# A change to a kernel

A Trainium2 kernel in Tile. Each change is traced through the code before it is run; then its result is given, and at the end why.

## The inputs

From the reference program:

~~~python
D_MODEL = 1024
BATCH = 1
SEQ = 256
DEPTH = 2
DEC_BATCH = 1
DEC_SEQ = 512
PAST_LEN = 128
HEAD_DIM = 64
GRID_W = 64
NA_HEADS = 8
NA_WIN_ROWS = 8
NA_WIN_COLS = 16
NA_QCOLS = 16
NA_KCOLS = 32
GQA_Q_HEADS = 8
GQA_KV_HEADS = 2
AXIAL_THETA = 10000.0
DIFF_HEADS = 8
D_FF = 4 * D_MODEL
ROPE_THETA = 10000.0
Q_BLOCK = 128
NORM_EPS = 1e-6
QK_NORM_EPS = 1e-6
SUBLN_EPS = 1e-5
A_WIDTH = NA_HEADS * HEAD_DIM
B_Q_WIDTH = GQA_Q_HEADS * HEAD_DIM
B_KV_WIDTH = GQA_KV_HEADS * HEAD_DIM
EVEN_IN = 3 * A_WIDTH + B_Q_WIDTH + 2 * B_KV_WIDTH
EVEN_OUT = A_WIDTH + B_Q_WIDTH
EVEN_SPLITS = [A_WIDTH, 2 * A_WIDTH, 3 * A_WIDTH, 3 * A_WIDTH + B_Q_WIDTH,
               3 * A_WIDTH + B_Q_WIDTH + B_KV_WIDTH]
DIFF_WIDTH = 2 * DIFF_HEADS * HEAD_DIM
ODD_IN = 3 * DIFF_WIDTH
ODD_SPLITS = [DIFF_WIDTH, 2 * DIFF_WIDTH]
N_EVEN = (DEPTH + 1) // 2
N_ODD = DEPTH // 2
kernel_name = "hybrid_natten_gqa_diffattn_encoder"
_drawn_inputs = setup_inputs
def setup_inputs(seed: int = 0) -> dict:
    key = jax.random.key(seed)
    ks = jax.random.split(key, 24)
    f32 = jnp.float32
    def normal(k, shape, scale):
        return jax.random.normal(k, shape, dtype=f32) * scale
    def gain(k, shape):
        return 1.0 + 0.02 * jax.random.normal(k, shape, dtype=f32)
    return {
        "x_prompt": normal(ks[0], (BATCH, SEQ, D_MODEL), 1.0),
        "x_sample": normal(ks[1], (DEC_BATCH, DEC_SEQ, D_MODEL), 1.0),
        "ln_mix_e": gain(ks[2], (N_EVEN, D_MODEL)),
        "w_in_e": normal(ks[3], (N_EVEN, D_MODEL, EVEN_IN), D_MODEL ** -0.5),
        "rpb": normal(ks[4], (N_EVEN, NA_HEADS, 2 * NA_WIN_ROWS - 1, 2 * NA_WIN_COLS - 1), 0.02),
        "q_norm_b": gain(ks[5], (N_EVEN, HEAD_DIM)),
        "k_norm_b": gain(ks[6], (N_EVEN, HEAD_DIM)),
        "w_out_e": normal(ks[7], (N_EVEN, EVEN_OUT, D_MODEL), EVEN_OUT ** -0.5),
        "ln_mix_o": gain(ks[8], (N_ODD, D_MODEL)),
        "w_in_o": normal(ks[9], (N_ODD, D_MODEL, ODD_IN), D_MODEL ** -0.5),
        "lambda_q1": normal(ks[10], (N_ODD, HEAD_DIM), 0.1),
        "lambda_k1": normal(ks[11], (N_ODD, HEAD_DIM), 0.1),
        "lambda_q2": normal(ks[12], (N_ODD, HEAD_DIM), 0.1),
        "lambda_k2": normal(ks[13], (N_ODD, HEAD_DIM), 0.1),
        "subln_g": gain(ks[14], (N_ODD, 2 * HEAD_DIM)),
        "w_out_o": normal(ks[15], (N_ODD, DIFF_WIDTH, D_MODEL), DIFF_WIDTH ** -0.5),
        "ln_mlp": gain(ks[16], (DEPTH, D_MODEL)),
        "w_up": normal(ks[17], (DEPTH, D_MODEL, D_FF), D_MODEL ** -0.5),
        "w_down": normal(ks[18], (DEPTH, D_FF, D_MODEL), D_FF ** -0.5),
        "ln_f": gain(ks[19], (D_MODEL,)),
    }
def setup_inputs(seed=0):
    import zlib
    import numpy as np
    out = dict(_drawn_inputs(seed))
    spreads = {}
    factors = {'ln_mix_e': 8.0,
     'rpb': 8.0,
     'q_norm_b': 8.0,
     'k_norm_b': 8.0,
     'ln_mix_o': 5.414,
     'lambda_q1': 200.0,
     'subln_g': 134.715,
     'ln_f': 22.993,
     'lambda_q2': 64.0,
     'lambda_k2': 30.24,
     'ln_mlp': 3.363}
    for name, (base, spread) in spreads.items():
        noise = np.random.default_rng([zlib.crc32(name.encode()), seed]).standard_normal(out[name].shape)
        drawn = base * np.exp(spread * noise) if base else spread * noise
        out[name] = jnp.asarray(drawn.astype(out[name].dtype))
    for name, factor in factors.items():
        out[name] = (out[name] * factor).astype(out[name].dtype)
    return out
~~~

## The kernel

This version passes the check below.

~~~python
import math
from contextlib import ExitStack
import numpy as np
import concourse.bass as bass
import concourse.tile as tile
from concourse import mybir
from concourse.masks import make_identity
from concourse._compat import with_exitstack
F32 = mybir.dt.float32
F32R = mybir.dt.float32r
AF = mybir.ActivationFunctionType
ALU = mybir.AluOpType
AX = mybir.AxisListType
P = 128
D = 1024
KD = D // P
TS = 512
TP = 256
NT = TS + TP
TT = NT // P
HD = 64
FF = 4 * D
NG = 4
GF = FF // P // NG
MASKED = -3.0e38
LAM_INIT = 0.8 - 0.6 * math.exp(-0.3)
SEGS = ((0, TS), (TS, NT))
@with_exitstack
def kernel_body(ctx: ExitStack, tc: tile.TileContext, a: dict, y: bass.AP):
    nc = tc.nc
    cpool = ctx.enter_context(tc.tile_pool(name="cpool", bufs=1))
    wpool = ctx.enter_context(tc.tile_pool(name="wpool", bufs=1))
    xpool = ctx.enter_context(tc.tile_pool(name="xpool", bufs=1))
    spool = ctx.enter_context(tc.tile_pool(name="spool", bufs=8))
    psum = ctx.enter_context(tc.tile_pool(name="psum", bufs=4, space=bass.MemoryType.PSUM))
    dram = ctx.enter_context(tc.tile_pool(name="dram", bufs=1, space=bass.MemoryType.DRAM))
    ident = cpool.tile([P, P], F32, name="ident")
    make_identity(nc, ident)
    ones = cpool.tile([P, 2], F32, name="ones")
    nc.vector.memset(ones, 1.0)
    nhalf = cpool.tile([P, 8], F32, name="nhalf")
    nc.vector.memset(nhalf, -0.5)
    gains = cpool.tile([P, 5, KD], F32, name="gains")
    nc.scalar.dma_start(gains, a["gains"])
    G_E, G_O, G_M0, G_M1, G_F = range(5)
    def ps_tile(tag, name):
        return psum.tile([P, 512], F32, tag=tag, name=name)
    woff = {}
    def wload(src, width, pieces=1):
        off = woff.get(src, 0)
        woff[src] = off + P * width
        raw = wpool.tile([P, 1024], F32, tag="wraw", name="wraw", bufs=3)[:, :width]
        view = a[src][off : off + P * width].rearrange("(p w) -> p w", w=width)
        w = width // pieces
        return raw, [lambda s=slice(i * w, (i + 1) * w): nc.sync.dma_start(raw[:, s], view[:, s]) for i in range(pieces)]
    def wsplit(hi, lo, raw, g, dve=False):
        if g is None:
            nc.scalar.activation(hi, raw, AF.Copy)
            nc.vector.tensor_tensor(out=lo, in0=raw, in1=hi.bitcast(F32), op=ALU.subtract)
            return
        if dve:
            nc.vector.tensor_scalar(hi, raw, g, None, op0=ALU.mult)
        else:
            nc.scalar.activation(hi, raw, AF.Copy, scale=g)
        nc.vector.scalar_tensor_tensor(out=lo, in0=raw, scalar=g, in1=hi.bitcast(F32), op0=ALU.mult, op1=ALU.subtract)
    def whilo(width):
        return (wpool.tile([P, 1024], F32R, tag="whi", name="whi", bufs=4)[:, :width],
                wpool.tile([P, 1024], F32R, tag="wlo", name="wlo", bufs=4)[:, :width])
    def wtile(src, blocks, width):
        raw, loads = wload(src, width)
        loads[0]()
        hi, lo = whilo(width)
        w = width // len(blocks)
        for i, g in enumerate(blocks):
            s = slice(i * w, (i + 1) * w)
            wsplit(hi[:, s], lo[:, s], raw[:, s], g)
        return hi, lo
    def wcol(tiles):
        def col(k, part, c0, w):
            b = (k % 4) * 256 + c0
            return tiles[k // 4][part][:, b : b + w]
        return col
    def gcol(g, k):
        return gains[:, g, k : k + 1]
    def wgroup(src, g):
        return wcol([wtile(src, [gcol(g, 4 * i + j) for j in range(4)], 1024) for i in range(2)])
    def split(src, name):
        hi = xpool.tile([P, NT], F32R, tag="xh", name=f"{name}h", bufs=8)
        lo = xpool.tile([P, NT], F32R, tag="xl", name=f"{name}l", bufs=8)
        nc.scalar.activation(hi, src, AF.Copy)
        nc.vector.tensor_tensor(out=lo, in0=src, in1=hi.bitcast(F32), op=ALU.subtract)
        return hi, lo
    class Norm:
        def __init__(self, temp):
            self.temp = temp
            self.acc = None
            self.n = 0
        def add(self, x, last=5):
            if self.acc is None:
                self.acc = cpool.tile([P, NT], F32, tag="acc", name="acc", bufs=1)
                nc.scalar.activation(self.acc, x, AF.Square)
            else:
                sq = self.temp()
                nc.scalar.activation(sq, x, AF.Square)
                eng = nc.vector if self.n >= last else nc.gpsimd
                eng.tensor_tensor(out=self.acc, in0=self.acc, in1=sq, op=ALU.add)
            self.n += 1
        def rstd(self):
            ss = ps_tile("at", "ss")
            for t in range(TT):
                nc.tensor.matmul(ss[:, 2 * t : 2 * t + 2], self.acc[:, t * P : (t + 1) * P], ones, start=True, stop=True)
            ms = spool.tile([P, TT], F32, tag="ms", name="ms", bufs=2)
            nc.vector.tensor_scalar(ms, ss[:, 0 : 2 * TT : 2], 1.0 / D, 1e-6, op0=ALU.mult, op1=ALU.add)
            rt = cpool.tile([P, TT], F32, tag="rt", name="rt", bufs=2)
            nc.gpsimd.tensor_tensor(out=rt, in0=ms, in1=nhalf[:, :TT], op=ALU.pow)
            return rt
    def spread(rt):
        R = cpool.tile([P, NT], F32, tag="R", name="R", bufs=1)
        for lo_, hi_ in SEGS:
            pb = ps_tile("at", "pb")
            for t in range(lo_ // P, hi_ // P):
                o = t * P - lo_
                nc.tensor.matmul(pb[:, o : o + P], rt[:, t : t + 1].broadcast_to([P, P]), ident, start=True, stop=True)
            nc.vector.tensor_copy(R[:, lo_:hi_], pb[:, : hi_ - lo_])
        return R
    def proj_tok(col, xs, t, ps):
        tk = slice(t * P, (t + 1) * P)
        for k in range(KD):
            xh, xl = xs[k]
            for i, (st, part) in enumerate(((xh, 0), (xh, 1), (xl, 0))):
                nc.tensor.matmul(ps[:, :256], st[:, tk], col(k, part, 0, 256),
                                 start=(k == 0 and i == 0), stop=(k == KD - 1 and i == 2))
            if k % 2 == 1:
                yield
    def proj_feat(lhs, xs, nk, pa, pb):
        for k in range(nk):
            xh, xl = xs[k]
            for i, (part, mv) in enumerate(((0, xh), (0, xl), (1, xh))):
                w = lhs(k, part)
                for ps, (s, e) in ((pa, SEGS[0]), (pb, SEGS[1])):
                    nc.tensor.matmul(ps[:, : e - s], w, mv[:, s:e],
                                     start=(k == 0 and i == 0), stop=(k == nk - 1 and i == 2))
            yield
    def run(gen):
        for _ in gen:
            pass
    class Chain:
        def __init__(self, gens):
            self.it = (None for g in gens for _ in g())
            self.n = 0
            self.due = []
        def later(self, steps, fn):
            self.due.append((self.n + steps, fn))
        def pull(self, to):
            while self.n < to:
                if next(self.it, self) is self:
                    break
                self.n += 1
                while self.due and self.due[0][0] <= self.n:
                    self.due.pop(0)[1]()
        def drain(self):
            self.pull(1 << 30)
            for _, fn in self.due:
                fn()
            self.due = []
    def attention(units, chain, targets):
        prev = None
        n = len(targets) - 1
        for i in range(n):
            a, b = targets[i], targets[i + 1]
            chain.pull(a)
            u = units[i]()
            u[0]()
            chain.pull(a + (b - a) // 2)
            if prev:
                prev[2]()
            chain.pull(b)
            u[1]()
            if prev:
                prev[3]()
            prev = u
        prev[2]()
        prev[3]()
    def evac_halves(pa, pb, fn):
        fn(pa[:, :TS], slice(0, TS))
        fn(pb[:, :TP], slice(TS, NT))
    def scores(out, q, k):
        nc.tensor.matmul(out, q[0], k[0], start=True, stop=False)
        nc.tensor.matmul(out, q[0], k[1], start=False, stop=False)
        nc.tensor.matmul(out, q[1], k[0], start=False, stop=True)
    flip = [0]
    def transposed(pool, blocks, tag, name):
        n = len(blocks)
        pt = ps_tile("at", f"{name}_ps")
        for i, b in enumerate(blocks):
            nc.tensor.transpose(out=pt[:, i * P : (i + 1) * P], in_=b, identity=ident)
        sb = pool.tile([P, 512], F32, tag=tag, name=name)
        flip[0] ^= 1
        if flip[0]:
            nc.vector.tensor_copy(sb[:, : n * P], pt[:, : n * P])
        else:
            nc.scalar.activation(sb[:, : n * P], pt[:, : n * P], AF.Copy)
        return sb
    def o_out(o_tok, pt, o_tile, t):
        nc.tensor.transpose(out=pt, in_=o_tok, identity=ident)
        nc.scalar.activation(o_tile[:, t * P : (t + 1) * P], pt, AF.Copy)
    def pair_norm(pool, pv, l2):
        ri = spool.tile([P, 2], F32, tag="ri", name="ri")
        nc.vector.reciprocal(ri, l2)
        o_tok = pool.tile([P, P], F32, tag="o_tok", name="o_tok", bufs=2)
        nc.vector.tensor_tensor(
            out=o_tok.rearrange("p (a b) -> p a b", b=HD),
            in0=pv[:, :256].rearrange("p (a b) -> p a b", b=HD)[:, 0:4:3, :],
            in1=ri[:, :, None].broadcast_to([P, 2, HD]), op=ALU.mult)
        return o_tok
    def ramp(marks):
        r = [int(round(m0 + (m1 - m0) * i / TT)) for m0, m1 in zip(marks, marks[1:]) for i in range(TT)]
        return r + [marks[-1]]
    def xo_tile(name):
        return xpool.tile([P, NT], F32, tag="xo", name=name, bufs=9)
    def even_attention():
        es = ExitStack()
        ap = es.enter_context(tc.tile_pool(name="eattn", bufs=2))
        xs, loads = [], []
        nm = Norm(lambda: ap.tile([P, NT], F32, tag="v", name="sq", bufs=3))
        raws, x0s = [], []
        for i in range(2):
            raw, ld = wload("w_in_e", 1024, 2)
            raws.append(raw)
            for j in range(2):
                loads.append(ld[j])
                for k in (4 * i + 2 * j, 4 * i + 2 * j + 1):
                    x0 = xo_tile("x0")
                    x0s.append(x0)
                    loads.append(lambda x0=x0, k=k: nc.sync.dma_start(x0, a["xT"][:, k, :]))
        for ld in loads:
            ld()
        w0 = [whilo(1024) for _ in range(2)]
        for k in range(KD):
            c = slice((k % 4) * 256, (k % 4) * 256 + 256)
            wsplit(w0[k // 4][0][:, c], w0[k // 4][1][:, c], raws[k // 4][:, c], gcol(G_E, k), True)
            xs.append(split(x0s[k], "x"))
            nm.add(x0s[k], 6)
        col0 = wcol(w0)
        rt = nm.rstd()
        ropeE = xo_tile("ropeE").rearrange("p (a t d) -> p a t d", a=2, d=HD)
        nc.scalar.dma_start(ropeE, a["ropeE"])
        qkg = ap.tile([P, 4, HD], F32, tag="qkg", name="qkg", bufs=1)
        nc.scalar.dma_start(qkg, a["qkg"])
        tabs = []
        for i, sc in ((0, HD ** -0.5), (1, 1.0)):
            tb = ropeE if i else xo_tile("tabq").rearrange("p (a t d) -> p a t d", a=2, d=HD)
            for j in range(2):
                nc.vector.scalar_tensor_tensor(
                    out=tb[:, j], in0=ropeE[:, j], scalar=sc,
                    in1=qkg[:, 2 * i + j, None, :].broadcast_to([P, TT, HD]), op0=ALU.mult, op1=ALU.mult)
            tabs.append(tb)
        def norm_rope(ps, nh, t, tab):
            w = nh * HD
            r = rt[:, t : t + 1]
            work = xo_tile("work")
            t0, t1, t2 = (work[:, i * 256 : i * 256 + w] for i in range(3))
            nc.scalar.activation(t0, ps, AF.Square, scale=r)
            ss = spool.tile([P, 4], F32, tag="ss", name="ss")[:, :nh]
            nc.vector.tensor_reduce(out=ss, in_=t0.rearrange("p (h d) -> p h d", d=HD), axis=AX.X, op=ALU.add)
            nc.vector.tensor_scalar(ss, ss, 1.0 / HD, 1e-6, op0=ALU.mult, op1=ALU.add)
            rn = spool.tile([P, 4], F32, tag="rn", name="rn")[:, :nh]
            nc.gpsimd.tensor_tensor(out=rn, in0=ss, in1=nhalf[:, :nh], op=ALU.pow)
            nc.vector.tensor_tensor(out=t1.rearrange("p (h d) -> p h d", d=HD), in0=ps.rearrange("p (h d) -> p h d", d=HD),
                                    in1=tab[:, 0, t, None, :].broadcast_to([P, nh, HD]), op=ALU.mult)
            xv = ps.rearrange("p (h a b d) -> p h a b d", a=2, b=2, d=16)
            tv = t2.rearrange("p (h a b d) -> p h a b d", a=2, b=2, d=16)
            bv = tab[:, 1, t, :].rearrange("p (a b d) -> p a b d", a=2, b=2, d=16)
            for b in range(2):
                nc.vector.tensor_tensor(
                    out=tv[:, :, :, b, :], in0=xv[:, :, :, 1 - b, :],
                    in1=bv[:, None, :, b, :].broadcast_to([P, nh, 2, 16]), op=ALU.mult)
            nc.vector.tensor_tensor(out=t1, in0=t1, in1=t2, op=ALU.add)
            nc.vector.tensor_scalar(rn, rn, r, None, op0=ALU.mult)
            for h in range(nh):
                c = slice(h * HD, (h + 1) * HD)
                nc.scalar.activation(t0[:, c], t1[:, c], AF.Copy, scale=rn[:, h : h + 1])
            return t0
        def put_T(o, dst, t):
            pt = ps_tile("at", "qkT")
            for i, d in enumerate(dst):
                c = slice(i * P, (i + 1) * P)
                tk = slice(t * P, (t + 1) * P)
                nc.tensor.transpose(out=pt[:, c], in_=o[:, c], identity=ident)
                nc.scalar.activation(d[:, 0, tk], pt[:, c], AF.Copy)
                nc.vector.tensor_tensor(out=d[:, 1, tk], in0=pt[:, c], in1=d[:, 0, tk].bitcast(F32), op=ALU.subtract)
        def qk(name):
            return ap.tile([P, 2, NT], F32R, tag="qk", name=name, bufs=7)
        kT, gv, gq, nv, nqk = [], [], {}, {}, {}
        def proj_kv():
            col = col0
            kT.append(qk("gk"))
            gv.append(ap.tile([P, 9, P], F32, tag="v", name="gv", bufs=3))
            for t in range(TT):
                ps = ps_tile("mm" if t < 4 else "at", "kvp")
                yield from proj_tok(col, xs, t, ps)
                nc.scalar.activation(gv[0][:, t, :], ps[:, P:256], AF.Copy, scale=rt[:, t : t + 1])
                o = norm_rope(ps[:, :P], 2, t, tabs[1])
                chain.later(9, lambda o=o, t=t: put_T(o, kT[:1], t))
        def proj_q(s):
            col = wgroup("w_in_e", G_E)
            for j in range(2):
                gq[2 * s + j] = qk(f"gq{2 * s + j}")
            for t in range(TT):
                ps = ps_tile("mm", "qp")
                yield from proj_tok(col, xs, t, ps)
                o = norm_rope(ps[:, :256], 4, t, tabs[0])
                chain.later(9, lambda o=o, t=t: put_T(o, [gq[2 * s], gq[2 * s + 1]], t))
        def gqa_unit(j, t):
            if t == 0:
                o[j] = xo_tile("go")
            q, k, v, o_tile = gq[j], kT[0], gv[0], o[j]
            tk = slice(t * P, (t + 1) * P)
            k0, nk = (0, 4) if t < 4 else (TS, 2)
            ks = slice(k0, k0 + nk * P)
            l2 = spool.tile([P, 2], F32, tag="l2", name="l2")
            es_, pts, st = [], [], {}
            def f_s():
                for h in range(2):
                    hp = slice(h * HD, (h + 1) * HD)
                    s = ps_tile("at", "gs")[:, : nk * P]
                    scores(s, (q[hp, 0, tk], q[hp, 1, tk]), (k[hp, 0, ks], k[hp, 1, ks]))
                    m = spool.tile([P, 1], F32, tag="m", name="m")
                    nc.vector.tensor_reduce(out=m, in_=s, axis=AX.X, op=ALU.max, negate=True)
                    e = ap.tile([P, 512], F32, tag="e", name="ge", bufs=3)
                    nc.scalar.activation(e[:, : nk * P], s, AF.Exp, bias=m, scale=1.0, accum_out=l2[:, h : h + 1])
                    es_.append(e)
            def f_t():
                for h in range(2):
                    pts.append(transposed(ap, [es_[h][:, i * P : (i + 1) * P] for i in range(nk)], "pt", "gpt"))
            def f_v():
                pv = ps_tile("at", "gpv")
                for h in range(2):
                    for i in range(nk):
                        nc.tensor.matmul(pv[:, h * P : (h + 1) * P], pts[h][:, i * P : (i + 1) * P],
                                         v[:, k0 // P + i, :], start=(i == 0), stop=(i == nk - 1))
                st["o"], st["pv"] = pair_norm(ap, pv, l2), pv
            def f_o():
                o_out(st["o"], st["pv"][:, 256:384], o_tile, t)
            return f_s, f_t, f_v, f_o
        def proj_v(n):
            col = wgroup("w_in_e", G_E)
            vs = [ap.tile([P, 9, P], F32, tag="v", name=f"nv{2 * n + j}", bufs=3) for j in range(2)]
            nv[2 * n], nv[2 * n + 1] = vs
            for t in range(TT):
                ps = ps_tile("mm", "vp")
                yield from proj_tok(col, xs, t, ps)
                for j in range(2):
                    nc.scalar.activation(vs[j][:, t, :], ps[:, j * P : (j + 1) * P], AF.Copy, scale=rt[:, t : t + 1])
            for v in vs:
                nc.sync.dma_start(v[0:64, 6:9, :], v[64:128, 0:3, :])
                nc.sync.dma_start(v[64:128, 6:9, :], v[0:64, 1:4, :])
        Rs = []
        def proj_pair(p):
            if not Rs:
                Rs.append(spread(rt))
            R = Rs[0]
            col = wgroup("w_in_e", G_E)
            nqk[p] = []
            for j, sc in ((0, HD ** -0.5), (1, 1.0)):
                d = qk(f"n{p}_{j}")
                nqk[p].append(d)
                pa, pb = ps_tile("mm", "npa"), ps_tile("mm", "npb")
                yield from proj_feat(lambda k, part: col(k, part, j * P, P), xs, KD, pa, pb)
                tmp = xo_tile("ntmp")
                def ev(ps, s):
                    nc.vector.scalar_tensor_tensor(out=tmp[:, s], in0=ps, scalar=sc, in1=R[:, s], op0=ALU.mult, op1=ALU.mult)
                evac_halves(pa, pb, ev)
                nc.scalar.activation(d[:, 0], tmp, AF.Copy)
                nc.vector.tensor_tensor(out=d[:, 1], in0=tmp, in1=d[:, 0].bitcast(F32), op=ALU.subtract)
        BAND = (0, 64, 192, 256)
        VT = ((0, 1), (6, 7), (7, 8), (2, 3), (4, 5), (4, 5))
        BI = (0, 1, 1, 2, 3, 4)
        nbias = {}
        def na_unit(p, t):
            if t == 0:
                o[4 + p] = xo_tile("no")
            q, k = nqk[p]
            v, o_tile = nv[p], o[4 + p]
            if BI[t] not in nbias or nbias[BI[t]][0] != p:
                b = ap.tile([P, 2, 256], F32, tag="nbias", name="nbias", bufs=3)
                nc.sync.dma_start(b, a["bias"][p, BI[t]])
                nbias[BI[t]] = (p, b)
            bias = nbias[BI[t]][1]
            tk = slice(t * P, (t + 1) * P)
            k0 = BAND[t] if t < 4 else TS
            ks = slice(k0, k0 + 256)
            l2 = spool.tile([P, 2], F32, tag="l2", name="l2")
            st = {}
            def f_s():
                s = ps_tile("at", "ns")
                e = st["e"] = ap.tile([P, 512], F32, tag="e", name="ne", bufs=3)
                for h in range(2):
                    hp = slice(h * HD, (h + 1) * HD)
                    c = slice(h * 256, (h + 1) * 256)
                    scores(s[:, c], (q[hp, 0, tk], q[hp, 1, tk]), (k[hp, 0, ks], k[hp, 1, ks]))
                    m = spool.tile([P, 1], F32, tag="m", name="m")
                    nc.vector.tensor_tensor_reduce(out=e[:, c], in0=s[:, c], in1=bias[:, h], scale=-1.0,
                                                   scalar=3.4e38, op0=ALU.add, op1=ALU.min, accum_out=m)
                    nc.scalar.activation(e[:, c], e[:, c], AF.Exp, bias=m, scale=-1.0, accum_out=l2[:, h : h + 1])
            def f_t():
                st["pt"] = transposed(ap, [st["e"][:, i * P : (i + 1) * P] for i in range(4)], "pt", "npt")
            def f_v():
                pv, pt = ps_tile("at", "npv"), st["pt"]
                for h in range(2):
                    for i in range(2):
                        nc.tensor.matmul(pv[:, h * P : (h + 1) * P], pt[:, (2 * h + i) * P : (2 * h + i + 1) * P],
                                         v[:, VT[t][i], :], start=(i == 0), stop=(i == 1))
                st["o"], st["pv"] = pair_norm(ap, pv, l2), pv
            def f_o():
                o_out(st["o"], st["pv"][:, 256:384], o_tile, t)
            return f_s, f_t, f_v, f_o
        o = [None] * 8
        x = [None] * KD
        G = lambda f, *args: lambda: f(*args)
        chain = Chain([proj_kv, G(proj_q, 0), G(proj_q, 1), G(proj_v, 0), G(proj_pair, 0), G(proj_pair, 1),
                       G(proj_v, 1), G(proj_pair, 2), G(proj_pair, 3),
                       lambda: out_proj("w_out_e", o, None, lambda m: a["xT"][:, m, :], x, 0)])
        units = [G(gqa_unit, j, t) for j in range(4) for t in range(TT)]
        units += [G(na_unit, p, t) for p in range(4) for t in range(TT)]
        attention(units, chain, ramp((52, 74, 92, 110, 126, 142, 174, 196, 232)))
        chain.drain()
        return o, x, es
    def odd_attention(xs, nm, sg, spill):
        es = ExitStack()
        ap = es.enter_context(tc.tile_pool(name="oattn", bufs=2))
        rope = ap.tile([P, 2, TT, 2, HD // 2], F32, tag="ropeO", name="ropeO", bufs=1)
        nc.scalar.dma_start(rope, a["ropeO"])
        lam = ap.tile([P, 4, HD], F32, tag="lam", name="lam", bufs=1)
        nc.scalar.dma_start(lam, a["lam"])
        lprod = ap.tile([P, 2, HD], F32, tag="lprod", name="lprod", bufs=1)
        nc.vector.tensor_tensor(out=lprod, in0=lam[:, 0:4:2, :], in1=lam[:, 1:4:2, :], op=ALU.mult)
        lsum = ap.tile([P, 2], F32, tag="lsum", name="lsum", bufs=1)
        nc.vector.tensor_reduce(out=lsum, in_=lprod, axis=AX.X, op=ALU.add)
        lexp = ap.tile([P, 2], F32, tag="lexp", name="lexp", bufs=1)
        nc.scalar.activation(lexp, lsum, AF.Exp)
        neglam = ap.tile([P, 1], F32, tag="neglam", name="neglam", bufs=1)
        nc.vector.tensor_scalar(neglam, lexp[:, 1:2], lexp[:, 0:1], LAM_INIT, op0=ALU.subtract, op1=ALU.subtract)
        rt = nm.rstd()
        vs, qks = {}, {}
        def proj_v(n):
            col = wgroup("w_in_o", G_O)
            v = vs[n] = ap.tile([P, TT, 256], F32, tag="v", name=f"dv{n}", bufs=2)
            for t in range(TT):
                ps = ps_tile("mm", "dvp")
                yield from proj_tok(col, xs, t, ps)
                nc.scalar.activation(v[:, t, :], ps[:, :256], AF.Copy, scale=rt[:, t : t + 1])
        def put_T(o, d, t):
            pt = ps_tile("at", "dqkT")
            tk = slice(t * P, (t + 1) * P)
            for i in range(2):
                nc.tensor.transpose(out=pt[:, i * P : (i + 1) * P], in_=o[:, i * P : (i + 1) * P], identity=ident)
            v = pt[:, :256].rearrange("p (a b) -> p a b", b=P)
            nc.scalar.activation(d[0][:, :, tk], v, AF.Copy)
            nc.vector.tensor_tensor(out=d[1][:, :, tk], in0=v, in1=d[0][:, :, tk].bitcast(F32), op=ALU.subtract)
        def proj_qk(h):
            col = wgroup("w_in_o", G_O)
            d = qks[h] = [ap.tile([P, 2, NT], F32R, tag="qk", name=f"d{h}_{i}", bufs=6) for i in range(2)]
            for t in range(TT):
                ps = ps_tile("mm", "dqk")
                yield from proj_tok(col, xs, t, ps)
                r = rt[:, t : t + 1]
                t1 = ap.tile([P, 256], F32, tag="t1", name="t1", bufs=2)
                t2 = ap.tile([P, 256], F32, tag="t2", name="t2", bufs=2)
                for g in range(2):
                    c = slice(g * P, (g + 1) * P)
                    for tt, j in ((t1, 0), (t2, 1)):
                        nc.vector.scalar_tensor_tensor(
                            out=tt[:, c].rearrange("p (a d) -> p a d", d=32),
                            in0=ps[:, c].rearrange("p (a d) -> p a d", d=32), scalar=r,
                            in1=rope[:, j, t, g, None, :].broadcast_to([P, 4, 32]), op0=ALU.mult, op1=ALU.mult)
                o = ap.tile([P, 256], F32, tag="rope_o", name="rope_o", bufs=3)
                ov = o.rearrange("p (g c b d) -> p b g c d", g=2, c=2, b=2)
                v1 = t1.rearrange("p (g b c d) -> p b g c d", g=2, b=2, c=2)
                v2 = t2.rearrange("p (g b c d) -> p b g c d", g=2, b=2, c=2)
                nc.gpsimd.tensor_tensor(out=ov[:, 0], in0=v1[:, 0], in1=v2[:, 1], op=ALU.subtract)
                nc.gpsimd.tensor_tensor(out=ov[:, 1], in0=v1[:, 1], in1=v2[:, 0], op=ALU.add)
                chain.later(4, lambda o=o, t=t: put_T(o, d, t))
        def diff_unit(h, t):
            if t == 0:
                o[h] = xo_tile("do")
            hi, lo = qks[h]
            v, o_tile = vs[h // 2], o[h]
            vc = slice((h % 2) * P, (h % 2) * P + P)
            tk = slice(t * P, (t + 1) * P)
            k0, nk = (0, 4) if t < 4 else (TS, 2)
            ks = slice(k0, k0 + nk * P)
            l2 = spool.tile([P, 2], F32, tag="l2", name="l2")
            ri = spool.tile([P, 2], F32, tag="ri", name="ri")
            st = {}
            def f_s():
                es_ = []
                for c in range(2):
                    hp = slice(c * HD, (c + 1) * HD)
                    s = ps_tile("at", "ds")[:, : nk * P]
                    scores(s, (hi[hp, 0, tk], lo[hp, 0, tk]), (hi[hp, 1, ks], lo[hp, 1, ks]))
                    m = spool.tile([P, 1], F32, tag="m", name="m")
                    nc.vector.tensor_reduce(out=m, in_=s, axis=AX.X, op=ALU.max, negate=True)
                    e = ap.tile([P, 512], F32, tag="e", name="de", bufs=4)[:, : nk * P]
                    nc.scalar.activation(e, s, AF.Exp, bias=m, scale=1.0, accum_out=l2[:, c : c + 1])
                    es_.append(e)
                nc.vector.reciprocal(ri, l2)
                cf = spool.tile([P, 1], F32, tag="cf", name="cf")
                nc.vector.scalar_tensor_tensor(out=cf, in0=ri[:, 1:2], scalar=l2[:, 0:1], in1=neglam, op0=ALU.mult, op1=ALU.mult)
                nc.vector.scalar_tensor_tensor(out=es_[0], in0=es_[1], scalar=cf, in1=es_[0], op0=ALU.mult, op1=ALU.add)
                st["e"] = es_[0]
            def f_t():
                st["pt"] = transposed(ap, [st["e"][:, i * P : (i + 1) * P] for i in range(nk)], "pt", "dpt")
            def f_v():
                pt = st["pt"]
                st["pv"] = ps_tile("at", "dpv")
                pv = st["pv"][:, :P]
                for i in range(nk):
                    nc.tensor.matmul(pv, pt[:, i * P : (i + 1) * P], v[:, k0 // P + i, vc], start=(i == 0), stop=(i == nk - 1))
                od = ap.tile([P, P], F32, tag="od", name="od", bufs=2)
                nc.scalar.activation(od, pv, AF.Copy, scale=ri[:, 0:1])
                sq = ap.tile([P, P], F32, tag="odq", name="odq", bufs=1)
                ss = spool.tile([P, 1], F32, tag="ss", name="ss")
                nc.scalar.activation(sq, od, AF.Square, accum_out=ss)
                nc.vector.tensor_scalar(ss, ss, 1.0 / P, 1e-5, op0=ALU.mult, op1=ALU.add)
                rn = spool.tile([P, 1], F32, tag="rn", name="rn")
                nc.gpsimd.tensor_tensor(out=rn, in0=ss, in1=nhalf[:, :1], op=ALU.pow)
                st["o"] = ap.tile([P, P], F32, tag="o_tok", name="o_tok", bufs=2)
                nc.vector.tensor_scalar(st["o"], od, rn[:, 0:1], None, op0=ALU.mult)
            def f_o():
                o_out(st["o"], st["pv"][:, P:256], o_tile, t)
            return f_s, f_t, f_v, f_o
        o = [None] * 8
        x = [None] * KD
        G = lambda f, *args: lambda: f(*args)
        order = []
        for h in range(8):
            order += [G(proj_v, h // 2)] * (h % 2 == 0) + [G(proj_qk, h)]
        chain = Chain(order + [lambda: out_proj("w_out_o", o, sg[:, 0:1], lambda m: spill[:, m, :], x, 0)])
        units = [G(diff_unit, h, t) for h in range(8) for t in range(TT)]
        attention(units, chain, ramp((54, 90, 126, 162, 198, 234, 270, 306, 336)))
        chain.drain()
        return o, x, es
    def out_proj(src, o, gain, xsrc, x, part):
        ks = range(0, 6) if part == 0 else range(6, 8)
        nk = len(ks)
        os_ = [split(o[k], "o") for k in ks]
        for m in range(KD):
            if part == 0:
                hi, lo = wtile(src, [gain], nk * P)
                base = 0
            else:
                if m % 4 == 0:
                    hi, lo = wtile(src, [gain], 4 * nk * P)
                base = (m % 4) * nk * P
            pa, pb = ps_tile("mm", "opa"), ps_tile("mm" if part == 0 else "at", "opb")
            yield from proj_feat(lambda k, prt: (hi, lo)[prt][:, base + k * P : base + (k + 1) * P], os_, nk, pa, pb)
            if part == 0:
                x[m] = xo_tile("x1")
                nc.sync.dma_start(x[m], xsrc(m))
            xm = x[m]
            evac_halves(pa, pb, lambda ps, s: nc.vector.tensor_tensor(out=xm[:, s], in0=ps, in1=xm[:, s], op=ALU.add))
    def split_norm(x, pool):
        nm = Norm(lambda: pool.tile([P, NT], F32, tag="sq", name="sq", bufs=1))
        xs = []
        for m in range(KD):
            xs.append(split(x[m], "x"))
            nm.add(x[m])
        return xs, nm
    def mlp(layer, x, xs, nm, mp):
        g = G_M0 + layer
        R = spread(nm.rstd())
        nxt, nn = [], Norm(lambda: mp.tile([P, NT], F32, tag="sq", name="sq", bufs=1))
        for grp in range(NG):
            hs = []
            for fp in range(GF // 2):
                col = wgroup("w_up", g)
                for f in range(2):
                    pa, pb = ps_tile("mm", "upa"), ps_tile("at", "upb")
                    run(proj_feat(lambda k, part: col(k, part, f * P, P), xs, KD, pa, pb))
                    av = mp.tile([P, NT], F32, tag="av", name="av", bufs=2)
                    evac_halves(pa, pb, lambda ps, s: nc.vector.scalar_tensor_tensor(
                        out=av[:, s], in0=ps, scalar=0.0, in1=R[:, s], op0=ALU.max, op1=ALU.mult))
                    nc.scalar.activation(av, av, AF.Square)
                    hh = mp.tile([P, NT], F32R, tag="hh", name="hh", bufs=10)
                    hl = mp.tile([P, NT], F32R, tag="hl", name="hl", bufs=10)
                    nc.scalar.activation(hh, av, AF.Copy)
                    nc.vector.tensor_tensor(out=hl, in0=av, in1=hh.bitcast(F32), op=ALU.subtract)
                    hs.append((hh, hl))
            for mq in range(KD // 2):
                ws = [wtile("w_down", [None], 1024) for _ in range(2)]
                for mi in range(2):
                    m = 2 * mq + mi
                    pa, pb = ps_tile("mm", "dna"), ps_tile("at", "dnb")
                    run(proj_feat(lambda k, part: ws[k // 4][part][:, (k % 4) * 256 + mi * P : (k % 4) * 256 + mi * P + P],
                              hs, GF, pa, pb))
                    xm = x[m]
                    evac_halves(pa, pb, lambda ps, s: nc.vector.tensor_tensor(out=xm[:, s], in0=ps, in1=xm[:, s], op=ALU.add))
                    if grp == NG - 1:
                        if layer == 0:
                            nxt.append(split(xm, "x"))
                        nn.add(xm)
        return nxt, nn
    o, x, es = even_attention()
    run(out_proj("w_out_e", o, None, None, x, 1))
    es.close()
    ms = ExitStack()
    mp = ms.enter_context(tc.tile_pool(name="mlp0", bufs=2))
    xs, nm = split_norm(x, mp)
    xs, nm = mlp(0, x, xs, nm, mp)
    spill = dram.tile([P, KD, NT], F32, name="spill")
    for m in range(KD):
        nc.sync.dma_start(spill[:, m, :], x[m])
    ms.close()
    sg = cpool.tile([P, 1], F32, name="sg")
    nc.scalar.dma_start(sg, a["subln"])
    nc.vector.tensor_scalar(sg, sg, 1.0 - LAM_INIT, None, op0=ALU.mult)
    o, x, es = odd_attention(xs, nm, sg, spill)
    run(out_proj("w_out_o", o, sg[:, 0:1], None, x, 1))
    es.close()
    mp = ctx.enter_context(tc.tile_pool(name="mlp1", bufs=2))
    xs, nm = split_norm(x, mp)
    _, nm = mlp(1, x, xs, nm, mp)
    R = spread(nm.rstd())
    for k in range(KD):
        yt = mp.tile([P, NT], F32, tag="av", name="yt", bufs=2)
        nc.vector.scalar_tensor_tensor(out=yt, in0=x[k], scalar=gains[:, G_F, k : k + 1], in1=R, op0=ALU.mult, op1=ALU.mult)
        nc.sync.dma_start(y[:, k, :], yt)
def _rope(pos, dim):
    inv = np.float32(1.0) / np.power(10000.0, np.arange(0, dim, 2, dtype=np.float32) / np.float32(dim), dtype=np.float64).astype(np.float32)
    ang = (pos.astype(np.float32)[:, None] * inv[None, :]).astype(np.float64)
    return np.cos(ang).astype(np.float32), np.sin(ang).astype(np.float32)
def _orders():
    ps = np.arange(TS).reshape(8, 64).T.reshape(-1)
    pp = np.arange(TP).reshape(4, 64).T.reshape(-1)
    return ps, pp
def _tok(tab):
    return np.ascontiguousarray(np.moveaxis(tab.reshape(TT, P, *tab.shape[1:]), 0, 1))
def _bias(rpb):
    out = np.full((8, P, 5, 256), MASKED, dtype=rpb.dtype)
    def fill(i, qrow, qcol, krow, kcol):
        win0 = np.clip(qcol - 8, 0, 48)[:, None]
        ok = (kcol[None] >= win0) & (kcol[None] < win0 + 16)
        dr = np.where(ok, krow[None] - qrow[:, None] + 7, 0)
        dc = np.where(ok, kcol[None] - qcol[:, None] + 15, 0)
        out[:, :, i, :] = np.where(ok[None], rpb[:, dr, dc], out[:, :, i, :])
    q, k = np.arange(P), np.arange(256)
    for i, (blk, band) in enumerate(((0, 0), (1, 8), (3, 32))):
        fill(i, q % 8, 16 * blk + q // 8, k % 8, band + k // 8)
    for i in range(2):
        fill(3 + i, q % 4, 32 * i + q // 4, k % 4, k // 4)
    return out.reshape(4, 2, P, 5, 256).transpose(0, 3, 2, 1, 4)
def _blk(w, cols):
    w = w[:, cols].reshape(2, 4, P, -1)
    return np.ascontiguousarray(w.transpose(0, 2, 1, 3)).reshape(-1)
def _layout(i):
    r = np.arange
    pos_s, pos_p = _orders()
    x = np.concatenate([i["x_sample"][0][pos_s], i["x_prompt"][0][pos_p]], 0)
    d = {"xT": np.ascontiguousarray(x.T.reshape(KD, P, NT).transpose(1, 0, 2))}
    g = np.stack([i["ln_mix_e"][0], i["ln_mix_o"][0], i["ln_mlp"][0], i["ln_mlp"][1], i["ln_f"]])
    d["gains"] = np.ascontiguousarray(g.reshape(5, KD, P).transpose(2, 0, 1))
    heads = np.concatenate([[j, j + 4] for j in range(4)])
    hcols = lambda base, hs: np.concatenate([base + h * HD + r(HD) for h in hs])
    we = i["w_in_e"][0]
    parts = [_blk(we, 2048 + r(256))]
    parts += [_blk(we, hcols(1536, heads[4 * s : 4 * s + 4])) for s in range(2)]
    vpart = lambda n: _blk(we, 1024 + n * 256 + r(256))
    npart = lambda p: _blk(we, np.concatenate([p * P + r(P), 512 + p * P + r(P)]))
    parts += [vpart(0), npart(0), npart(1), vpart(1), npart(2), npart(3)]
    d["w_in_e"] = np.concatenate(parts)
    wo = i["w_in_o"][0]
    halves = r(P).reshape(2, 2, 32).transpose(1, 0, 2).reshape(-1)
    parts = []
    for h in range(8):
        if h % 2 == 0:
            parts.append(_blk(wo, 2048 + h * P + r(256)))
        parts.append(_blk(wo, np.concatenate([h * P + halves, 1024 + h * P + halves])))
    d["w_in_o"] = np.concatenate(parts)
    def out_layout(w):
        w = w.reshape(8, P, KD, P)
        p0 = w[:6].transpose(2, 1, 0, 3).reshape(-1)
        p1 = w[6:].reshape(2, P, 2, 4, P).transpose(2, 1, 3, 0, 4).reshape(-1)
        return np.concatenate([p0, p1])
    wx = i["w_out_e"][0]
    d["w_out_e"] = out_layout(np.concatenate([wx[hcols(512, heads)], wx[:512]], 0))
    d["w_out_o"] = out_layout(i["w_out_o"][0])
    wu = i["w_up"].reshape(2, 2, 4, P, FF // 256, 256)
    d["w_up"] = wu.transpose(0, 4, 1, 3, 2, 5).reshape(-1)
    wd = i["w_down"].reshape(2, NG, 2, 4, P, D // 256, 256)
    d["w_down"] = wd.transpose(0, 1, 5, 2, 4, 3, 6).reshape(-1)
    d["bias"] = _bias(i["rpb"][0])
    rep = lambda v: np.broadcast_to(v, (P, *v.shape))
    sw = np.concatenate([r(16, 32), r(0, 16), r(48, 64), r(32, 48)])
    gq, gk = i["q_norm_b"][0], i["k_norm_b"][0]
    d["qkg"] = rep(np.stack([gq, gq[sw], gk, gk[sw]]))
    d["lam"] = rep(np.stack([i["lambda_q1"][0], i["lambda_k1"][0], i["lambda_q2"][0], i["lambda_k2"][0]]))
    d["subln"] = i["subln_g"][0][:, None]
    pos = np.concatenate([pos_s, pos_p])
    cr, sr = _rope(pos // 64, 32)
    cc, sc = _rope(pos % 64, 32)
    ca = np.concatenate([cr, cr, cc, cc], 1)
    sa = np.concatenate([-sr, sr, -sc, sc], 1)
    d["ropeE"] = np.stack([_tok(ca), _tok(sa)], 1)
    c1, s1 = _rope(pos, HD)
    sc8 = np.float32(HD ** -0.5)
    d["ropeO"] = np.stack([_tok(np.stack([t * sc8, t], 1)) for t in (c1, s1)], 1)
    return d
def kernel(**inputs):
    import concourse.bacc as _bacc
    from concourse.bass_utils import run_bass_kernel_spmd as _run
    lay = _layout({k: np.asarray(v) for k, v in inputs.items()})
    nc = _bacc.Bacc("TRN2", target_bir_lowering=False, num_devices=1)
    arrays, aps = {}, {}
    for name, v in lay.items():
        v = np.ascontiguousarray(v)
        arrays[f"in_{name}_dram"] = v
        aps[name] = nc.dram_tensor(f"in_{name}_dram", v.shape, mybir.dt.from_np(v.dtype), kind="ExternalInput").ap()
    y = nc.dram_tensor("out_0_dram", (P, KD, NT), F32, kind="ExternalOutput").ap()
    with tile.TileContext(nc) as tc:
        kernel_body(tc, aps, y)
    res = _run(nc, [arrays], core_ids=[0]).results[0]["out_0_dram"]
    yt = res.transpose(2, 1, 0).reshape(NT, D)
    pos_s, pos_p = _orders()
    ys, yp = np.empty((1, TS, D), yt.dtype), np.empty((1, TP, D), yt.dtype)
    ys[0, pos_s] = yt[:TS]
    yp[0, pos_p] = yt[TS:]
    return yp, ys
~~~

## The check

Each version is built for the chip and then run in the instruction-level simulator with its race detector on. The run must end, and the outputs must be finite and agree with the reference within bounds. A version can fail by a data race, a semaphore race, a deadlock, NaN or inf, wrong values, a read of memory that it has not written, or a refusal by the build. The simulator fills memory that was never written with NaN and refuses most reads of bytes that still belong to an earlier tile. Tile gives a tile its slot at its first write; tiles of one tag take their slots in the order in which the code first writes them, while other ready work may be reordered; a deadlock over slots is found when the kernel is built.

## Change 1, to the kernel above

~~~diff
--- before.py
+++ after.py
@@ -283,10 +283,11 @@
             return t0
         def put_T(o, dst, t):
             pt = ps_tile("at", "qkT")
-            for i, d in enumerate(dst):
-                c = slice(i * P, (i + 1) * P)
-                tk = slice(t * P, (t + 1) * P)
+            cs = [slice(i * P, (i + 1) * P) for i in range(len(dst))]
+            tk = slice(t * P, (t + 1) * P)
+            for c in cs:
                 nc.tensor.transpose(out=pt[:, c], in_=o[:, c], identity=ident)
+            for c, d in zip(cs, dst):
                 nc.scalar.activation(d[:, 0, tk], pt[:, c], AF.Copy)
                 nc.vector.tensor_tensor(out=d[:, 1, tk], in0=pt[:, c], in1=d[:, 0, tk].bitcast(F32), op=ALU.subtract)
         def qk(name):
@@ -399,6 +400,8 @@
                     hp = slice(h * HD, (h + 1) * HD)
                     c = slice(h * 256, (h + 1) * 256)
                     scores(s[:, c], (q[hp, 0, tk], q[hp, 1, tk]), (k[hp, 0, ks], k[hp, 1, ks]))
+                for h in range(2):
+                    c = slice(h * 256, (h + 1) * 256)
                     m = spool.tile([P, 1], F32, tag="m", name="m")
                     nc.vector.tensor_tensor_reduce(out=e[:, c], in0=s[:, c], in1=bias[:, h], scale=-1.0,
                                                    scalar=3.4e38, op0=ALU.add, op1=ALU.min, accum_out=m)
~~~

### Trace

1. The hunks.
- Hunk 1, `put_T` of `even_attention`: one loop becomes two. All transposes into the PSUM tile `pt` (tag "at", [128, 512] fp32) come first, then the ScalarE copies and VectorE subtracts into `d` (tag "qk", F32R). `cs` and `tk` are built before the loops.
- Hunk 2, `f_s` of `na_unit`: both `scores` groups into `s` (tag "at") come first. A second loop then recomputes `c` and issues `m`, the `tensor_tensor_reduce` and the `Exp` into `e`, `l2`.

2. Hunk 1, indices. `proj_kv` calls `put_T(o, kT[:1], t)`, so `len(dst)` is 1, `cs` = [0:128], and the sequence is one transpose, one copy, one subtract, as before. `proj_q` passes two tiles, so `cs` = [0:128, 128:256]. `o` is `t0`, of width 4·64 = 256, so both slices lie inside it. `tk` is 0:128 at t=0, 384:512 at t=3 and 640:768 at t=5, inside NT = 768. `zip(cs, dst)` pairs 0:128 with `gq[2s]` and 128:256 with `gq[2s+1]`, the pairing `enumerate` gave.

3. Does the second transpose spoil the first block, now read after it? A [128, 512] fp32 tile is 2 KiB per partition, one bank. The Trainium skill, "PSUM — Partial Sum Buffer", states that a `first_mm` write clears the written-bits over the bank and quadrants but leaves the data, still readable by VectorE and ScalarE. Nothing accumulates into `pt`, and columns 0:128 are not rewritten. Both transposes use all 128 rows, so they share a row tile.

4. Hunk 1, ordering. ScalarE and VectorE read `pt` after both TensorE writes. Tile tracks these read-after-write edges and serializes two engines on one bank of a tile. The subtract reads `d[:, 0, tk]`, written by the line just above it in the second loop. The "qk" tiles are still first written in the order `gq[2s]`, `gq[2s+1]`. The transposes wait only on `o`, `ident` and the slot of `pt`, so no new slot edge appears.

5. Hunk 2, accumulation groups. TensorE now issues: head 0 into 0:256 with start True, False, False; head 1 into 256:512 with start True, False, False. Are two groups open together? `scores` ends with `stop=True` before the next call begins. Head 1's `start=True` clears head 0's bits after its third matmul, and no later matmul adds to 0:256. The data stays, by the rule of step 3.

6. Hunk 2, names. The second loop uses `c`, `h`, `s`, `e`, `bias`, `l2`, `m`. `c` is recomputed (0:256, then 256:512), and `hp` is not used there. `e[:, c]` is written by the reduce before `Exp` reads it. Two "m" tiles are written in the same order, with `bufs=8`.

7. Hunk 2, neighbours on TensorE. The operands are `q[hp, 0, tk]` and `k[hp, 0, ks]`. For h=0, `hp` is 0:64; for h=1 it is 64:128. The Trainium skill, "TensorE: Matmul & The Clock Gate", states that the row position of a tile follows the start partition of the operands, and that matmuls in distinct row groups run concurrently, starting a few nanoseconds apart. Head 0 is row tile 0 and head 1 is row tile 64. Both write `s`, one bank, on all 128 partitions (`tk` spans 128 queries), so all four quadrants are shared.

8. What ordered them before? The old sequence was head 0 matmuls, VectorE `tensor_tensor_reduce` reading `s[:, 0:256]`, then head 1 matmuls. Tile's bank tracking made the reduce wait for head 0 and made head 1's writes wait for the reduce, a chain through completion semaphores. The new order puts the reduce after all six matmuls, so that chain is gone.

9. Does anything else separate matmul 3 from matmul 4? No instruction touching `s` lies between them, and their columns are disjoint. Tile gives two TensorE instructions queue order only, and names writes from different row tiles into one bank as the case it does not cover. The PSUM page says software must synchronize different row tiles on one bank, and records error 1004 at four or more fp32 columns; these write 256. In-order start and end does not prevent overlap. A wait on input data could delay head 1, but `d[:, 0]` and `d[:, 1]` are written whole over 128 partitions, so head 0 has already met those waits. The conflict stands at the first unit, p=0, t=0, and recurs in all 24.

10. Remaining places. `gqa_unit` and `diff_unit` take a fresh `ps_tile` per head and are untouched. No tile, shape or `bufs` changes, so space is the same.

11. Weighing. Hunk 1 closes on the written-bits rule and Tile's bank edges. Hunk 2 removes the only ordering between row tile 0 and row tile 64 writing the bank of `s`. That missing order is structural and holds on every schedule. Wrong sums would only follow from it. The code that detects this conflict is not printed, so a builder refusal or a pass stays possible. The forecast is a PSUM bank conflict reported as a data race.

Verdict before the run: it fails with a data race (chance of passing: 10 in 100).

### Result

The version failed with a data race.

~~~text
PsumBankConflict: PSUM bank conflict (core 0): PE WRITE(ns_2592) and the earlier PE WRITE(ns_2592) both use PSUM bank 0, partitions 0-31, and nothing orders them: the earlier instruction is PE instruction #1284 and engine PE is only synchronized with PE instructions through #1264. PSUM collision: two Tensor Engine matmuls from different row tiles (stationary operands at SBUF partitions 0 and 64, tiling mode 64x128) write the same PSUM bank quadrant (partitions 0-127 and 0-127) without ordering. The PE array runs different row tiles of one tiling mode concurrently; on trn2 this is NRT error 1004 (PSUM_COLLISION) at 4 or more fp32 columns per matmul and silently wrong sums at 1-2 columns.
Prior Instruction I-2596 :  PE Matmult out=[dt.float32@ns_2592_set:[[512, 128], [1, 256]]] in=[dt.float32r@n0_1_2089_set:[[1536, 64], [1, 256]], dt.float32r@n0_0_1908_set+768:[[1536, 64], [1, 128]]] start_tensor_calc=False stop_tensor_calc=True tile_size=(64, 128) tile_position=(0, 0) 
Current Instruction I-2597 :  PE Matmult out=[dt.float32@ns_2592_set+256:[[512, 128], [1, 256]]] in=[dt.float32r@n0_1_2089_set+98304:[[1536, 64], [1, 256]], dt.float32r@n0_0_1908_set+98304:[[1536, 64], [1, 128]]] start_tensor_calc=True stop_tensor_calc=False tile_size=(64, 128) tile_position=(64, 0) 
~~~

## Trying a fix

Steps 7 to 9 found this fault. PE #1284, I-2596, is head 0's closing matmul at position (0, 0). I-2597 is head 1's opening one at (64, 0). Both write `ns_2592`, bank 0. A repair needs a separate bank per head, keeping both `scores` calls first.

~~~diff
--- before.py
+++ after.py
@@ -395,14 +395,13 @@
             st = {}
             def f_s():
-                s = ps_tile("at", "ns")
+                s = [ps_tile("at", "ns")[:, :256] for _ in range(2)]
                 e = st["e"] = ap.tile([P, 512], F32, tag="e", name="ne", bufs=3)
                 for h in range(2):
                     hp = slice(h * HD, (h + 1) * HD)
-                    c = slice(h * 256, (h + 1) * 256)
-                    scores(s[:, c], (q[hp, 0, tk], q[hp, 1, tk]), (k[hp, 0, ks], k[hp, 1, ks]))
+                    scores(s[h], (q[hp, 0, tk], q[hp, 1, tk]), (k[hp, 0, ks], k[hp, 1, ks]))
                 for h in range(2):
                     c = slice(h * 256, (h + 1) * 256)
                     m = spool.tile([P, 1], F32, tag="m", name="m")
-                    nc.vector.tensor_tensor_reduce(out=e[:, c], in0=s[:, c], in1=bias[:, h], scale=-1.0,
+                    nc.vector.tensor_tensor_reduce(out=e[:, c], in0=s[h], in1=bias[:, h], scale=-1.0,
                                                    scalar=3.4e38, op0=ALU.add, op1=ALU.min, accum_out=m)
                     nc.scalar.activation(e[:, c], e[:, c], AF.Exp, bias=m, scale=-1.0, accum_out=l2[:, h : h + 1])
~~~

Each head now writes its own one-bank tile, so the two row tiles never share a live bank, and a reused slot waits for the earlier reader. The values and columns of `e` are unchanged. The new risk is slots: `f_s` holds two of the four "at" slots while `gpv` or `npv` of the previous unit may hold another. Both score tiles are freed by their reduces, which need no further "at" slot. Two tags of four banks still fill eight. Chance of passing: 93 in 100.

The patched version passed the check.

The run confirms that the patched version passes the simulator's check; it was not run on a chip. The patch cures the fault and keeps both `scores` calls ahead of the reduces. It gives up one more "at" slot per unit while the scores live. "A repair needs a separate bank per head" is too strong: an ordering between the heads' matmuls would also do. The `put_T` hunk passed alongside, but no run tested it alone.

## Why change 1 failed

Matmuls of one tiling mode from different row tiles may not write one PSUM bank and quadrant together, and software has to order them. The rule stands in the message and in the Trainium skill, "PSUM — Partial Sum Buffer", which records the collision as measured on trn2, so a chip would be harmed too. Before the change, the `tensor_tensor_reduce` of head 0 stood between the heads, and same-bank serialization of two engines likely made head 1 wait for it.

The trace in hindsight. Steps 7 to 9 decided it and hold. Step 8's semaphore chain rests on Tile's bank tracking; no run shows the chain directly, though the pass before the change fits it. Step 11's doubt is settled: the build accepted the kernel and the run reported the conflict. The patched version keeps the reordered `put_T` and passes, which fits steps 2 to 4. The failing run stopped at its first conflict, so it does not show the recurrence in all 24 units.

To carry over. When a change moves a VectorE or ScalarE read of a PSUM tile out from between two matmul groups, check the start partitions of their operands. If they differ, as 0 and 64 do, and the outputs share a bank and quadrant, that read may have been the only ordering.
